# A change to a kernel

A Trainium2 kernel in Tile. Each change is traced through the code before it is run; then its result is given, and at the end why.

## The reference

~~~python
import math
import jax, jax.numpy as jnp
from jax import lax
import numpy as np
D_MODEL = 2048
BATCH = 1
SEQ = 512
DEPTH = 1
CONV_WIDTH = D_MODEL // 2
ATTN_WIDTH = D_MODEL - CONV_WIDTH
DIFF_HEAD_DIM = 64
V_HEAD_DIM = 2 * DIFF_HEAD_DIM
N_DIFF_HEADS = ATTN_WIDTH // V_HEAD_DIM
CONV_KERNEL = 31
D_FF = -(-8 * D_MODEL // (3 * 256)) * 256
IN_WIDTH = 2 * CONV_WIDTH + 3 * ATTN_WIDTH
Q_BLOCK = 128
EPS = 1e-6
LN_EPS = 1e-5
kernel_name = "hymba_conformer_conv_diff_attn_swiglu"
def rmsnorm(x, g):
    xf = x.astype(jnp.float32)
    y = xf * lax.rsqrt(jnp.mean(xf * xf, axis=-1, keepdims=True) + EPS)
    return (y * g.astype(jnp.float32)).astype(x.dtype)
def conformer_conv(u, w_dw, b_dw, ln_g, ln_b):
    a, gate = jnp.split(u, 2, axis=-1)
    h = a * jax.nn.sigmoid(gate)
    h = jnp.pad(h, ((0, 0), (CONV_KERNEL - 1, 0), (0, 0)))
    h = lax.conv_general_dilated(
        h, w_dw[:, None, :], window_strides=(1,), padding='VALID',
        dimension_numbers=('NWC', 'WIO', 'NWC'),
        feature_group_count=CONV_WIDTH) + b_dw
    hf = h.astype(jnp.float32)
    mu = jnp.mean(hf, axis=-1, keepdims=True)
    var = jnp.mean(jnp.square(hf - mu), axis=-1, keepdims=True)
    hf = (hf - mu) * lax.rsqrt(var + LN_EPS) * ln_g.astype(jnp.float32) + ln_b.astype(jnp.float32)
    return jax.nn.silu(hf).astype(u.dtype)
def diff_attention(q, k, v, lam):
    seq = q.shape[1]
    scale = DIFF_HEAD_DIM ** -0.5
    outs = []
    for i in range(seq // Q_BLOCK):
        q0 = i * Q_BLOCK
        kend = q0 + Q_BLOCK
        qb = q[:, q0:kend]
        kb = k[:, :kend]
        vb = v[:, :kend]
        s = jnp.einsum('bqhcd,bkhcd->bhcqk', qb, kb).astype(jnp.float32) * scale
        qpos = q0 + jnp.arange(Q_BLOCK)[:, None]
        kpos = jnp.arange(kend)[None, :]
        s = jnp.where(kpos <= qpos, s, -jnp.inf)
        p = jax.nn.softmax(s, axis=-1)
        a = p[:, :, 0] - lam * p[:, :, 1]
        outs.append(jnp.einsum('bhqk,bkhd->bqhd', a.astype(v.dtype), vb))
    return jnp.concatenate(outs, axis=1)
def setup_inputs(seed: int = 0) -> dict:
    key = jax.random.key(seed)
    ks = jax.random.split(key, 20)
    f32 = jnp.float32
    nrm = lambda k, shape, s: jax.random.normal(k, shape, f32) * s
    return {
        "x": nrm(ks[0], (BATCH, SEQ, D_MODEL), 1.0),
        "norm1_g": 1.0 + nrm(ks[1], (DEPTH, D_MODEL), 0.02),
        "w_in": nrm(ks[2], (DEPTH, D_MODEL, IN_WIDTH), D_MODEL ** -0.5),
        "conv_w": nrm(ks[3], (DEPTH, CONV_KERNEL, CONV_WIDTH), CONV_KERNEL ** -0.5),
        "conv_b": nrm(ks[4], (DEPTH, CONV_WIDTH), 0.02),
        "conv_ln_g": 1.0 + nrm(ks[5], (DEPTH, CONV_WIDTH), 0.02),
        "conv_ln_b": nrm(ks[6], (DEPTH, CONV_WIDTH), 0.02),
        "lam_q1": nrm(ks[7], (DEPTH, DIFF_HEAD_DIM), 0.1),
        "lam_k1": nrm(ks[8], (DEPTH, DIFF_HEAD_DIM), 0.1),
        "lam_q2": nrm(ks[9], (DEPTH, DIFF_HEAD_DIM), 0.1),
        "lam_k2": nrm(ks[10], (DEPTH, DIFF_HEAD_DIM), 0.1),
        "subln_g": 1.0 + nrm(ks[11], (DEPTH, V_HEAD_DIM), 0.02),
        "w_out": nrm(ks[12], (DEPTH, D_MODEL, D_MODEL), D_MODEL ** -0.5),
        "norm2_g": 1.0 + nrm(ks[13], (DEPTH, D_MODEL), 0.02),
        "w_gate": nrm(ks[14], (DEPTH, D_MODEL, D_FF), D_MODEL ** -0.5),
        "w_up": nrm(ks[15], (DEPTH, D_MODEL, D_FF), D_MODEL ** -0.5),
        "w_down": nrm(ks[16], (DEPTH, D_FF, D_MODEL), D_FF ** -0.5),
        "final_g": 1.0 + nrm(ks[17], (D_MODEL,), 0.02),
    }
def reference(x, norm1_g, w_in, conv_w, conv_b, conv_ln_g, conv_ln_b,
              lam_q1, lam_k1, lam_q2, lam_k2, subln_g, w_out, norm2_g,
              w_gate, w_up, w_down, final_g):
    B, S, _ = x.shape
    c2 = 2 * CONV_WIDTH
    for l in range(DEPTH):
        lam_init = 0.8 - 0.6 * math.exp(-0.3 * l)
        h = rmsnorm(x, norm1_g[l])
        z = h @ w_in[l]
        u_conv = z[..., :c2]
        q = z[..., c2:c2 + ATTN_WIDTH].reshape(B, S, N_DIFF_HEADS, 2, DIFF_HEAD_DIM)
        k = z[..., c2 + ATTN_WIDTH:c2 + 2 * ATTN_WIDTH].reshape(B, S, N_DIFF_HEADS, 2, DIFF_HEAD_DIM)
        v = z[..., c2 + 2 * ATTN_WIDTH:].reshape(B, S, N_DIFF_HEADS, V_HEAD_DIM)
        conv_out = conformer_conv(u_conv, conv_w[l], conv_b[l], conv_ln_g[l], conv_ln_b[l])
        lam = (jnp.exp(jnp.sum(lam_q1[l].astype(jnp.float32) * lam_k1[l].astype(jnp.float32)))
               - jnp.exp(jnp.sum(lam_q2[l].astype(jnp.float32) * lam_k2[l].astype(jnp.float32)))
               + lam_init)
        o = diff_attention(q, k, v, lam)
        o = rmsnorm(o, subln_g[l]) * (1.0 - lam_init)
        attn_out = o.reshape(B, S, ATTN_WIDTH)
        mix = jnp.concatenate([conv_out, attn_out], axis=-1) @ w_out[l]
        x = x + mix
        h = rmsnorm(x, norm2_g[l])
        x = x + (jax.nn.silu(h @ w_gate[l]) * (h @ w_up[l])) @ w_down[l]
    return rmsnorm(x, final_g)
_first_inputs = setup_inputs
def setup_inputs(seed=0):
    import zlib
    import numpy as np
    out = dict(_first_inputs(seed))
    spreads = {}
    factors = {'norm1_g': 2.815,
     'conv_b': 3.78,
     'conv_ln_g': 5.96,
     'conv_ln_b': 6.963,
     'lam_k1': 3.034,
     'lam_q2': 7.799,
     'lam_k2': 8.0,
     'subln_g': 5.166,
     'norm2_g': 4.402,
     'final_g': 2.836}
    for name, (base, spread) in spreads.items():
        noise = np.random.default_rng([zlib.crc32(name.encode()), seed]).standard_normal(out[name].shape)
        drawn = base * np.exp(spread * noise) if base else spread * noise
        out[name] = __import__('jax').numpy.asarray(drawn.astype(out[name].dtype))
    for name, factor in factors.items():
        out[name] = (out[name] * factor).astype(out[name].dtype)
    return out
_narrow_inputs = setup_inputs
def setup_inputs(seed=0):
    out = dict(_narrow_inputs(seed))
    wider = {'conv_ln_g': 3.1,
     'lam_q1': 12.0,
     'lam_k1': 12.0,
     'lam_k2': 3.31,
     'subln_g': 3.07,
     'final_g': 3.18}
    for name, times in wider.items():
        mean = out[name].mean()
        out[name] = (mean + times * (out[name] - mean)).astype(out[name].dtype)
    return out
_drawn_inputs = setup_inputs
def setup_inputs(seed=0):
    import zlib
    import numpy as np
    out = dict(_drawn_inputs(seed))
    spreads = {}
    factors = {}
    for name, (base, spread) in spreads.items():
        noise = np.random.default_rng([zlib.crc32(name.encode()), seed]).standard_normal(out[name].shape)
        drawn = base * np.exp(spread * noise) if base else spread * noise
        out[name] = __import__('jax').numpy.asarray(drawn.astype(out[name].dtype))
    for name, factor in factors.items():
        out[name] = (out[name] * factor).astype(out[name].dtype)
    return out
~~~

## The kernel

This version passes the check below. Lines that stand in the diff are not repeated here, as marked.

~~~python
from collections import defaultdict, deque
from contextlib import ExitStack
import concourse.bass as bass
import concourse.tile as tile
from concourse import mybir
from concourse.masks import make_identity, make_causal_mask
from concourse._compat import with_exitstack
F32 = mybir.dt.float32
F32R = mybir.dt.float32r
BF16 = mybir.dt.bfloat16
I32 = mybir.dt.int32
AF = mybir.ActivationFunctionType
ALU = mybir.AluOpType
AX = mybir.AxisListType
P = 128
S = 512
TB = S // P
D = 2048
KT = D // P
CW = 1024
CT = CW // P
CK = 31
NH = 8
HD = 64
DFF = 5632
NPAIR = DFF // 256
EPS = 1e-6
# ... lines 28 to 38 stand in the diff
    regB = ctx.enter_context(tc.tile_pool(name="regB", bufs=1))
    wts = ctx.enter_context(tc.tile_pool(name="wts", bufs=1))
    small = ctx.enter_context(tc.tile_pool(name="small", bufs=2))
    ps = ctx.enter_context(tc.tile_pool(name="ps", bufs=1, space=bass.MemoryType.PSUM))
    def r32(ap):
        return ap.bitcast(F32)
    def mm_bank():
        return ps.tile([P, 512], F32, tag="mm", bufs=5, name="mm")
    def s_bank():
        return ps.tile([P, 512], F32, tag="s", bufs=2, name="s")
    def t_bank():
        return ps.tile([P, 512], F32, tag="t", bufs=1, name="t")
    def slotB(i, dt=F32):
        return regB.tile([P, 512], dt, tag=f"b{i}", name=f"b{i}")
    def slotA(i, dt=F32R):
        return regA.tile([P, 512], dt, tag=f"a{i}", name=f"a{i}")
    pp = const.tile([P, NPAR], F32, name="pp")
    nc.sync.dma_start(pp, par)
    ident = const.tile([P, P], F32, name="ident")
    make_identity(nc, ident)
    identb = const.tile([P, P], BF16, name="identb")
    make_identity(nc, identb)
    maskb = const.tile([P, P], BF16, name="maskb")
# ... lines 62 to 73 stand in the diff
        y0 = small.tile([P, n], I32, name=f"ny{n}", tag=f"ny{n}")
        nc.vector.tensor_scalar(y0, h, -1.0, float(0x5F3759DF), op0=ALU.mult, op1=ALU.add)
        cur = y0.bitcast(F32)
        for it in range(3):
            t = small.tile([P, n], F32, name=f"nt{n}", tag=f"nt{n}")
            nc.vector.scalar_tensor_tensor(t, cur, -0.5, cur, op0=ALU.mult, op1=ALU.mult)
            t2 = small.tile([P, n], F32, name=f"nu{n}", tag=f"nu{n}")
            nc.vector.tensor_tensor(t2, t, ms, op=ALU.mult)
            nxt = y if it == 2 else small.tile([P, n], F32, name=f"nz{n}", tag=f"nz{n}")
            nc.vector.scalar_tensor_tensor(nxt, t2, 1.5, cur, op0=ALU.add, op1=ALU.mult)
            cur = nxt
    def row_broadcast(dst, rt, diag):
        d3 = diag.rearrange("p (b t) -> p b t", b=TB)
        nc.vector.tensor_tensor(
            d3,
            ident.unsqueeze(1).to_broadcast([P, TB, P]),
            rt.unsqueeze(2).to_broadcast([P, TB, P]),
            op=ALU.mult,
        )
        b = t_bank()
        nc.tensor.matmul(b, lhsT=ones, rhs=diag, start=True, stop=True)
        nc.scalar.copy(dst, b)
    def rstd_from_colsums(ssum, ones_col, eps, rt):
        b = t_bank()
        for tb in range(TB):
            nc.tensor.matmul(
                b[:, tb : tb + 1], lhsT=ssum[:, tb * P : (tb + 1) * P], rhs=ones_col, start=True, stop=True
            )
# ... lines 102 to 107 stand in the diff
    def load(src):
        t = wts.tile([P, 1024], F32, tag="raw", bufs=3, name="raw")
        nc.sync.dma_start(t, src)
        return t
    def split_w(t):
        wh = wts.tile([P, 1024], F32R, tag="wh", bufs=3, name="wh")
# ... lines 114 to 127 stand in the diff
            for s in range(2):
                def run(wh, wl, kc=kc, s=s):
                    h3 = wh.rearrange("p (k c) -> p k c", k=4)
# ... lines 131 to 199 stand in the diff
        def post(accs):
            for i in range(2):
                ct = 2 * g + i
                av = slotB(36 + 2 * (g % 2) + i)
                gv = slotB(24 + i)
                nc.vector.tensor_tensor(av, accs[i], rB[0], op=ALU.mult)
                nc.vector.tensor_tensor(gv, accs[2 + i], rB[0], op=ALU.mult)
                nc.scalar.activation(gv, gv, AF.Sigmoid)
                nc.vector.tensor_tensor(av, av, gv, op=ALU.mult)
                cacc[ct] = slotB(ct)
                def tap(d, ct=ct, h=av):
                    j = CK - 1 - d
                    w = pp[:, C_CW + ct * CK + j : C_CW + ct * CK + j + 1]
                    c = cacc[ct]
                    if d == 0:
                        b = pp[:, C_CB + ct : C_CB + ct + 1]
                        nc.vector.tensor_scalar(c, h, w, b, op0=ALU.mult, op1=ALU.add)
                    else:
                        nc.vector.scalar_tensor_tensor(c[:, d:], h[:, : S - d], w, c[:, d:], op0=ALU.mult, op1=ALU.add)
# ... lines 219 to 261 stand in the diff
        nc.vector.scalar_tensor_tensor(cacc[ct], cacc[ct], g, lnr[0], op0=ALU.mult, op1=ALU.mult)
# ... lines 263 to 272 stand in the diff
        ex = small.tile([P, 2], F32, name="lex", tag="lex", bufs=1)
        nc.scalar.activation(ex, sm, AF.Exp)
        nc.vector.tensor_tensor(lam, ex[:, 0:1], ex[:, 1:2], op=ALU.subtract)
        nc.vector.tensor_scalar(lam, lam, LAM_INIT, None, op0=ALU.add)
    vt = {}
    attn = [None] * NH
    def v_post(half):
        def post(accs):
            for tb in range(TB):
                vt[half, tb] = slotB(16 + half * TB + tb)
                nc.scalar.activation(vt[half, tb], accs[tb], AF.Copy, scale=rt1[:, tb : tb + 1])
        return post
    qk = {}
    def qk_post(g):
        def post(accs):
            for i in range(2):
                for j in range(2):
                    t = slotB(24 + 4 * (g % 2) + 2 * j + i)
                    nc.vector.tensor_tensor(t, accs[2 * j + i], rB[0], op=ALU.mult)
                    qk[2 * g + i, j] = t
        return post
    class Head:
        pass
    heads = [Head() for _ in range(NH)]
    def scores(h, qb):
        H = heads[h]
        q, k = qk[h, 0], qk[h, 1]
        kend = (qb + 1) * P
        sb = []
        for c in range(2):
            b = s_bank()
            rows = slice(c * HD, (c + 1) * HD)
            nc.tensor.matmul(b[:, :kend], lhsT=q[rows, qb * P : kend], rhs=k[rows, :kend], start=True, stop=False)
            nc.tensor.matmul(b[:, qb * P : kend], lhsT=identb, rhs=maskb, start=False, stop=True)
            sb.append(b)
        scale = HD**-0.5
        p = []
        sums = small.tile([P, 2], F32, name="sums", tag="sums", bufs=3)
        for c in range(2):
            m = small.tile([P, 1], F32, name="m", tag="m", bufs=4)
            nc.vector.tensor_reduce(m, sb[c][:, :kend], axis=AX.X, op=ALU.max)
            nm = small.tile([P, 1], F32, name="nm", tag="nm", bufs=4)
            nc.vector.tensor_scalar(nm, m, -scale, None, op0=ALU.mult)
            t = slotB(32 + 2 * (qb % 2) + c)
            nc.scalar.activation(t[:, :kend], sb[c][:, :kend], AF.Exp, bias=nm, scale=scale, accum_out=sums[:, c : c + 1])
            p.append(t)
        rs = small.tile([P, 2], F32, name="rs", tag="rs", bufs=3)
        nc.vector.reciprocal(rs, sums)
        r2 = small.tile([P, 1], F32, name="r2", tag="r2", bufs=3)
        nc.vector.tensor_tensor(r2, rs[:, 1:2], lam, op=ALU.mult)
        nc.vector.tensor_scalar(p[1][:, :kend], p[1][:, :kend], r2, None, op0=ALU.mult)
        nc.vector.scalar_tensor_tensor(
            p[0][:, :kend], p[0][:, :kend], rs[:, 0:1], p[1][:, :kend], op0=ALU.mult, op1=ALU.subtract
        )
        H.a = getattr(H, "a", {})
        H.a[qb] = p[0]
    def transpose_a(h, qb):
        H = heads[h]
        b = t_bank()
        for kb in range(qb + 1):
            nc.tensor.transpose(b[:, kb * P : (kb + 1) * P], H.a[qb][:, kb * P : (kb + 1) * P], ident)
        aT = slotB(36 + qb % 2)
        nc.scalar.copy(aT[:, : (qb + 1) * P], b[:, : (qb + 1) * P])
        H.aT = getattr(H, "aT", {})
        H.aT[qb] = aT
    def attend(h, qb):
        H = heads[h]
        b = t_bank()
        half, col = divmod(h, 4)
        for kb in range(qb + 1):
            nc.tensor.matmul(
                b[:, :P],
                lhsT=H.aT[qb][:, kb * P : (kb + 1) * P],
                rhs=vt[half, kb][:, col * P : (col + 1) * P],
                start=kb == 0,
                stop=kb == qb,
            )
        if qb == 0:
# ... lines 351 to 358 stand in the diff
            rt = small.tile([P, TB], F32, name="rto", tag="rto")
            rsqrt_newton(rt, ms, TB)
            o3 = H.o.rearrange("p (b d) -> p b d", b=TB)
            nc.vector.tensor_tensor(o3, o3, rt.unsqueeze(2).to_broadcast([P, TB, P]), op=ALU.mult)
    def transpose_o(h):
        H = heads[h]
        b = t_bank()
        for qb in range(TB):
            nc.tensor.transpose(b[:, qb * P : (qb + 1) * P], H.o[:, qb * P : (qb + 1) * P], ident)
        attn[h] = slotB(8 + h)
        nc.vector.tensor_scalar(attn[h], b, pp[:, C_SG : C_SG + 1], 1.0 - LAM_INIT, op0=ALU.mult, op1=ALU.mult)
    def mix_split(kt):
        src = cacc[kt] if kt < CT else attn[kt - CT]
# ... lines 372 to 418 stand in the diff
        def post(accs):
            gs, us = [], []
            for i in range(2):
                g = slotA(24 + i, F32)
                u = slotA(26 + i, F32)
                nc.vector.tensor_tensor(g, accs[i], rB[1], op=ALU.mult)
                nc.vector.tensor_tensor(u, accs[2 + i], rB[1], op=ALU.mult)
                nc.scalar.activation(g, g, AF.Silu)
                gs.append(g)
                us.append(u)
            for i in range(2):
                nc.vector.tensor_tensor(us[i], us[i], gs[i], op=ALU.mult)
                hidh[slot + i] = slotA(slot + i)
                hidl[slot + i] = slotA(12 + slot + i)
                split(hidh[slot + i], hidl[slot + i], us[i])
# ... lines 434 to 446 stand in the diff
        per = 1 if g < 3 else 2
        for u in range(8):
            h, qb = 2 * g + u // TB, u % TB
            n = end + u // per
            at[n].append(lambda h=h, qb=qb: scores(h, qb))
            at[n + 1].append(lambda h=h, qb=qb: transpose_a(h, qb))
# ... lines 453 to 468 stand in the diff
                lambda kc, s, pr=pair0 + i: w_gu[s][pr, kc], h2h, h2l, gu_post(pair0 + i, 2 * i)
# ... lines 470 to 507 stand in the diff
        run(*halves[i])
        if post is not None:
            post()
        budget = 3.2
        while bg and budget > 0:
            c, f = bg.popleft()
# ... lines 514 to 554 stand in the diff
    x = f["x"][0]
    w_in = f["w_in"][0]
    def pairs(w):
        n = w.shape[1] // 256
        return w.reshape(4, 4, P, n, 256).transpose(3, 0, 2, 1, 4).reshape(n, 4, P, 1024)
    def blocks(w):
        n, m = w.shape[0] // 256, w.shape[1] // 512
        return w.reshape(n, 2, P, m, 512).transpose(3, 0, 2, 1, 4).reshape(m, n, P, 1024)
    conv = np.stack([pairs(w_in[:, :CW]), pairs(w_in[:, CW : 2 * CW])], axis=2)
    qk = np.stack([pairs(w_in[:, 2 * CW : 3 * CW]), pairs(w_in[:, 3 * CW : 4 * CW])], axis=2)
    col = lambda v: v.reshape(-1, P).T
# ... lines 566 to 579 stand in the diff
        "w_out": blocks(f["w_out"][0]),
        "w_gate": pairs(f["w_gate"][0]),
        "w_up": pairs(f["w_up"][0]),
# ... lines 583 to 589 stand in the diff
    import concourse.bacc as _bacc
    import concourse.tile as _tile
    from concourse import mybir as _mybir
    from concourse.bass_utils import run_bass_kernel_spmd as _run
    nc = _bacc.Bacc("TRN2", target_bir_lowering=False, num_devices=1)
    arrays = _layout(inputs)
    ap = {
# ... lines 597 to 607 stand in the diff
~~~

## The check

Each version is built for the chip and then run in the instruction-level simulator with its race detector on. The run must end, and the outputs must be finite and agree with the reference within bounds. A version can fail by a data race, a semaphore race, a deadlock, NaN or inf, wrong values, a read of memory that it has not written, or a refusal by the build. The simulator fills memory that was never written with NaN and refuses most reads of bytes that still belong to an earlier tile. Tile gives a tile its slot at its first write; tiles of one tag take their slots in the order in which the code first writes them, while other ready work may be reordered; a deadlock over slots is found when the kernel is built.

## Change 1, to the kernel above

~~~diff
--- before.py
+++ after.py
@@ -28,11 +28,12 @@
 LN_EPS = 1e-5
 LAM_INIT = 0.8 - 0.6
 NEG = -1e30
-FF_BLOCKS = [6, 5, 5, 5, 1]
-C_G1, C_G2, C_CB, C_LG, C_LB, C_SG, C_CW = 0, 16, 32, 40, 48, 56, 57
+FF_BLOCKS = [5, 5, 5, 5, 2]
+MIX0 = 80
+C_G1, C_G2, C_GF, C_CB, C_LG, C_LB, C_SG, C_CW = 0, 16, 32, 48, 56, 64, 72, 73
 NPAR = C_CW + CT * CK
 @with_exitstack
-def decoder_layer(ctx: ExitStack, tc, x, xT, w_in, w_out, w_gu, w_dn, par, lamv, final_g, out):
+def decoder_layer(ctx: ExitStack, tc, xT, w_in, w_out, w_gu, w_dn, par, lamv, out):
     nc = tc.nc
     const = ctx.enter_context(tc.tile_pool(name="const", bufs=1))
     regA = ctx.enter_context(tc.tile_pool(name="regA", bufs=1))
@@ -62,12 +63,20 @@
     make_causal_mask(nc, maskb, mask_val=NEG)
     ones = const.tile([P, P], F32, name="ones")
     nc.vector.memset(ones, 1.0)
-    ones_cw = const.tile([P, P], F32, name="ones_cw")
+    ones_cw = const.tile([P, 1], F32, name="ones_cw")
     nc.vector.memset(ones_cw, 1.0 / CW)
+    warm = const.tile([P, 1], F32, name="warm")
+    nc.scalar.activation(warm, ones[:, :1], AF.Square)
+    eps_t = const.tile([P, 1], F32, name="eps_t")
+    nc.vector.memset(eps_t, EPS)
     ones_d = const.tile([P, 1], F32, name="ones_d")
     nc.vector.memset(ones_d, 1.0 / D)
     rB = [const.tile([P, S], F32, name=f"rB{i}", tag="rB") for i in range(1)] + [None]
     rt1 = const.tile([P, TB], F32, name="rt1")
+    def sq_tile():
+        return wts.tile([P, S], F32, tag="sq", bufs=1, name="sq")
+    def sum_tile():
+        return wts.tile([P, S], F32, tag="sum", bufs=1, name="sum")
     def rsqrt_newton(y, ms, n):
         h = small.tile([P, n], I32, name=f"nh{n}", tag=f"nh{n}")
         nc.vector.tensor_scalar(h, ms.bitcast(I32), 1, None, op0=ALU.logical_shift_right)
@@ -102,6 +111,15 @@
         ms = small.tile([P, TB], F32, name="ms", tag="ms")
         nc.vector.tensor_scalar(ms, b[:, :TB], eps, None, op0=ALU.add)
         rsqrt_newton(rt, ms, TB)
+    def add_square(eng, acc, src):
+        if acc is None:
+            new = sum_tile()
+            nc.scalar.activation(new, src, AF.Square)
+            return new
+        sq = sq_tile()
+        nc.scalar.activation(sq, src, AF.Square)
+        eng.tensor_tensor(acc, acc, sq, op=ALU.add)
+        return acc
     def split(hi, lo, src):
         nc.scalar.copy(hi, src)
         nc.vector.tensor_tensor(lo, src, r32(hi), op=ALU.subtract)
@@ -114,14 +132,16 @@
         wl = wts.tile([P, 1024], F32R, tag="wl", bufs=3, name="wl")
         split(wh, wl, t)
         return wh, wl
-    def mm3(acc, ah, al, bh, bl, stationary, first, last):
-        if stationary == "a":
-            nc.tensor.matmul(acc, lhsT=ah, rhs=bh, start=first, stop=False)
-            nc.tensor.matmul(acc, lhsT=ah, rhs=bl, start=False, stop=False)
-            nc.tensor.matmul(acc, lhsT=al, rhs=bh, start=False, stop=last)
+    def mm3(acc, ah, al, bh, bl, first, last):
+        nc.tensor.matmul(acc, lhsT=ah, rhs=bh, start=first, stop=False)
+        nc.tensor.matmul(acc, lhsT=ah, rhs=bl, start=False, stop=False)
+        nc.tensor.matmul(acc, lhsT=al, rhs=bh, start=False, stop=last)
     steps = []
     at = defaultdict(list)
     bg = deque()
+    now = [0]
+    def later(n, f):
+        at[now[0] + n].append(f)
     def feature_group(src, hi, lo, post):
         accs = []
         for kc in range(4):
@@ -131,69 +151,64 @@
                     l3 = wl.rearrange("p (k c) -> p k c", k=4)
                     if kc == 0:
                         accs.extend([mm_bank(), mm_bank()])
-                    for c in range(2):
-                        for k in range(4):
-                            kt = kc * 4 + k
-                            mm3(
-                                accs[s * 2 + c],
-                                h3[:, k, c * P : (c + 1) * P],
-                                l3[:, k, c * P : (c + 1) * P],
-                                hi[kt],
-                                lo[kt],
-                                "a",
-                                kt == 0,
-                                kt == KT - 1,
-                            )
+                    order = [(c, k) for c in range(2) for k in range(4)]
+                    if kc == 0:
+                        order.sort(key=lambda ck: ck[1])
+                    for c, k in order:
+                        kt = kc * 4 + k
+                        cut = slice(c * P, (c + 1) * P)
+                        mm3(
+                            accs[s * 2 + c], h3[:, k, cut], l3[:, k, cut], hi[kt], lo[kt], kt == 0, kt == KT - 1
+                        )
                 last = kc == 3 and s == 1
                 steps.append((src(kc, s), run, (lambda: post(accs)) if last else None))
-    def token_group(src, n, hi, lo, post):
+    def block_group(src, n, hi, lo, post, tokens):
         accs = []
         for kc in range(n):
             def run(wh, wl, kc=kc):
                 h3 = wh.rearrange("p (k c) -> p k c", k=2)
                 l3 = wl.rearrange("p (k c) -> p k c", k=2)
                 if kc == 0:
-                    accs.extend(mm_bank() for _ in range(TB))
-                for tb in range(TB):
+                    accs.extend(mm_bank() for _ in range(4))
+                for i in range(4):
+                    cut = slice(i * P, (i + 1) * P)
                     for k in range(2):
                         kt = kc * 2 + k
-                        mm3(
-                            accs[tb],
-                            hi[kt][:, tb * P : (tb + 1) * P],
-                            lo[kt][:, tb * P : (tb + 1) * P],
-                            h3[:, k],
-                            l3[:, k],
-                            "a",
-                            kt == 0,
-                            kt == 2 * n - 1,
-                        )
+                        if tokens:
+                            ops = hi[kt][:, cut], lo[kt][:, cut], h3[:, k], l3[:, k]
+                        else:
+                            ops = h3[:, k, cut], l3[:, k, cut], hi[kt], lo[kt]
+                        mm3(accs[i], *ops, kt == 0, kt == 2 * n - 1)
             steps.append((src(kc), run, (lambda: post(accs)) if kc == n - 1 else None))
     xh = [None] * KT
     xl = [None] * KT
     mixh = [None] * KT
     mixl = [None] * KT
     ssum1 = [None]
-    def load_xT(c):
-        t = load(xT[c])
-        for k in range(2):
-            kt = 2 * c + k
-            src = t[:, k * S : (k + 1) * S]
-            g = pp[:, C_G1 + kt : C_G1 + kt + 1]
-            xh[kt] = slotA(kt)
-            xl[kt] = slotA(16 + kt)
-            nc.scalar.activation(xh[kt], src, AF.Copy, scale=g)
-            nc.vector.scalar_tensor_tensor(xl[kt], src, g, r32(xh[kt]), op0=ALU.mult, op1=ALU.subtract)
-            sq = slotB(40 + kt % 4)
-            nc.scalar.activation(sq, src, AF.Square)
-            if kt == 0:
-                ssum1[0] = sq
-            else:
-                new = slotB(44 + kt % 2)
-                nc.gpsimd.tensor_tensor(new, ssum1[0], sq, op=ALU.add)
-                ssum1[0] = new
+    b = t_bank()
+    for n in range(6):
+        nc.tensor.matmul(b[:, :P], lhsT=ones, rhs=ones, start=True, stop=True)
+    xraw = [None] * KT
+    def load_xT(kt):
+        xraw[kt] = slotB(kt)
+        nc.sync.dma_start(xraw[kt], xT[kt])
+    def split_xT(kt):
+        g = pp[:, C_G1 + kt : C_G1 + kt + 1]
+        xh[kt] = slotA(kt)
+        xl[kt] = slotA(16 + kt)
+        nc.scalar.activation(xh[kt], xraw[kt], AF.Copy, scale=g)
+        nc.vector.scalar_tensor_tensor(xl[kt], xraw[kt], g, r32(xh[kt]), op0=ALU.mult, op1=ALU.subtract)
+    def square_xT(kt):
+        t = xraw[kt]
+        nc.scalar.activation(t, t, AF.Square)
+        if kt == 1:
+            ssum1[0] = sum_tile()
+        if kt >= 1:
+            prev = xraw[0] if kt == 1 else ssum1[0]
+            nc.gpsimd.tensor_tensor(ssum1[0], prev, t, op=ALU.add)
     def finish_rms1():
         rstd_from_colsums(ssum1[0], ones_d, EPS, rt1)
-        row_broadcast(rB[0], rt1, slotB(46))
+        later(1, lambda: row_broadcast(rB[0], rt1, sq_tile()))
     cacc = [None] * CT
     csum = [None]
     def conv_post(g):
@@ -219,43 +234,38 @@
                 for j in range(CK):
                     bg.append((0.6, lambda j=j, tap=tap: tap(j)))
                 def add_sum(ct=ct):
-                    if ct == 0:
-                        csum[0] = cacc[0]
-                    else:
-                        new = slotB(44 + ct % 2)
-                        nc.gpsimd.tensor_tensor(new, csum[0], cacc[ct], op=ALU.add)
-                        csum[0] = new
+                    if ct == 1:
+                        csum[0] = sum_tile()
+                    if ct >= 1:
+                        prev = cacc[0] if ct == 1 else csum[0]
+                        nc.gpsimd.tensor_tensor(csum[0], prev, cacc[ct], op=ALU.add)
                 bg.append((0.0, add_sum))
             if g == 3:
-                bg.append((0.0, ln_mean))
+                bg.append((0.0, lambda: later(2, ln_mean)))
         return post
     lnm = [None]
     lnr = [None]
     def ln_mean():
         b = t_bank()
-        nc.tensor.matmul(b, lhsT=ones_cw, rhs=csum[0], start=True, stop=True)
+        nc.tensor.matmul(b, lhsT=ones, rhs=csum[0], start=True, stop=True)
         lnm[0] = slotB(46)
-        nc.scalar.copy(lnm[0], b)
+        nc.scalar.activation(lnm[0], b, AF.Copy, scale=1.0 / CW)
+        csum[0] = None
         for ct in range(CT):
             bg.append((0.6, lambda ct=ct: ln_center(ct)))
-        bg.append((1.5, ln_rstd))
+        bg.append((0.0, lambda: later(2, ln_rstd)))
+    def ln_center(ct):
+        nc.vector.tensor_tensor(cacc[ct], cacc[ct], lnm[0], op=ALU.subtract)
+        csum[0] = add_square(nc.gpsimd, csum[0], cacc[ct])
+    def ln_rstd():
+        rt = small.tile([P, TB], F32, name="rtln", tag="rtln")
+        rstd_from_colsums(csum[0], ones_cw, LN_EPS, rt)
+        later(1, lambda: ln_scale(rt))
+    def ln_scale(rt):
+        lnr[0] = slotB(47)
+        row_broadcast(lnr[0], rt, sq_tile())
         for ct in range(CT):
             bg.append((0.6, lambda ct=ct: ln_out(ct)))
-    def ln_center(ct):
-        nc.vector.tensor_tensor(cacc[ct], cacc[ct], lnm[0], op=ALU.subtract)
-        sq = slotB(40 + ct % 4)
-        nc.scalar.activation(sq, cacc[ct], AF.Square)
-        if ct == 0:
-            csum[0] = sq
-        else:
-            new = slotB(44 + ct % 2)
-            nc.gpsimd.tensor_tensor(new, csum[0], sq, op=ALU.add)
-            csum[0] = new
-    def ln_rstd():
-        rt = small.tile([P, TB], F32, name="rtln", tag="rtln")
-        rstd_from_colsums(csum[0], ones_cw[:, :1], LN_EPS, rt)
-        lnr[0] = slotB(47)
-        row_broadcast(lnr[0], rt, slotB(46))
     def ln_out(ct):
         g = pp[:, C_LG + ct : C_LG + ct + 1]
         b = pp[:, C_LB + ct : C_LB + ct + 1]
@@ -263,10 +273,10 @@
         nc.scalar.activation(cacc[ct], cacc[ct], AF.Silu, bias=b)
     lam = const.tile([P, 1], F32, name="lam")
     def compute_lam():
-        lv = small.tile([P, 4 * HD], F32, name="lv", tag="lv", bufs=1)
+        lv = slotB(30)[:, : 4 * HD]
         nc.sync.dma_start(lv, lamv.partition_broadcast(P))
         l4 = lv.rearrange("p (a b d) -> p a b d", a=2, b=2)
-        pr = small.tile([P, 2, HD], F32, name="lpr", tag="lpr", bufs=1)
+        pr = slotB(31)[:, : 2 * HD].rearrange("p (a d) -> p a d", a=2)
         nc.vector.tensor_tensor(pr, l4[:, :, 0], l4[:, :, 1], op=ALU.mult)
         sm = small.tile([P, 2], F32, name="lsm", tag="lsm", bufs=1)
         nc.vector.tensor_reduce(sm, pr, axis=AX.X, op=ALU.add)
@@ -351,8 +361,8 @@
             H.o = slotB(38 + h % 2)
             H.oss = small.tile([P, TB], F32, name="oss", tag="oss", bufs=2)
         nc.vector.tensor_copy(H.o[:, qb * P : (qb + 1) * P], b[:, :P])
-        junk = wts.tile([P, 512], F32, name="junk2", tag="junk", bufs=1)
-        nc.scalar.activation(junk[:, :P], b[:, :P], AF.Square, accum_out=H.oss[:, qb : qb + 1])
+        junk = wts.tile([P, P], F32, name="junk", tag="junk", bufs=1)
+        nc.scalar.activation(junk, b[:, :P], AF.Square, accum_out=H.oss[:, qb : qb + 1])
         if qb == TB - 1:
             ms = small.tile([P, TB], F32, name="ms", tag="ms")
             nc.vector.tensor_scalar(ms, H.oss, 1.0 / P, EPS, op0=ALU.mult, op1=ALU.add)
@@ -372,47 +382,37 @@
         mixh[kt] = slotA(kt)
         mixl[kt] = slotA(16 + kt)
         split(mixh[kt], mixl[kt], src)
-    xres = {}
-    ss2 = const.tile([P, TB, 4], F32, name="ss2")
+    xres = [None] * KT
+    ssum2 = [None]
     h2h = [None] * KT
     h2l = [None] * KT
     def load_xres(cb):
-        for tb in range(TB):
-            xres[tb, cb] = slotB(32 + (8 + 4 * cb + tb) % 16)
-            nc.sync.dma_start(xres[tb, cb], x[tb * P : (tb + 1) * P, cb * 512 : (cb + 1) * 512])
-    def wout_post(cb, base):
+        for f in range(4):
+            kt = cb * 4 + f
+            xres[kt] = slotB(32 + (8 + kt) % 16)
+            nc.sync.dma_start(xres[kt], xT[kt])
+    def wout_post(cb):
         def post(accs):
-            for tb in range(TB):
-                r = xres[tb, cb]
-                nc.vector.tensor_tensor(r, accs[tb], r, op=ALU.add)
-                junk = wts.tile([P, 512], F32, name="junk2", tag="junk", bufs=1)
-                nc.scalar.activation(junk, r, AF.Square, accum_out=ss2[:, tb, cb : cb + 1])
             for f in range(4):
-                at[base + f].append(lambda f=f: transpose_x2(cb, f))
+                kt = cb * 4 + f
+                r = xres[kt]
+                nc.vector.tensor_tensor(r, accs[f], r, op=ALU.add)
+                g = pp[:, C_G2 + kt : C_G2 + kt + 1]
+                h2h[kt] = slotB(kt, F32R)
+                h2l[kt] = slotB(16 + kt, F32R)
+                nc.scalar.activation(h2h[kt], r, AF.Copy, scale=g)
+                nc.vector.scalar_tensor_tensor(h2l[kt], r, g, r32(h2h[kt]), op0=ALU.mult, op1=ALU.subtract)
+                ssum2[0] = add_square(nc.vector, ssum2[0], r)
             if cb == 3:
-                at[base + 4].append(finish_rms2)
+                later(2, finish_rms2)
         return post
-    def transpose_x2(cb, f):
-        kt = cb * 4 + f
-        b = s_bank()
-        for tb in range(TB):
-            nc.tensor.transpose(b[:, tb * P : (tb + 1) * P], xres[tb, cb][:, f * P : (f + 1) * P], ident)
-        g = pp[:, C_G2 + kt : C_G2 + kt + 1]
-        h2h[kt] = slotB(kt, F32R)
-        h2l[kt] = slotB(16 + kt, F32R)
-        nc.scalar.activation(h2h[kt], b, AF.Copy, scale=g)
-        nc.vector.scalar_tensor_tensor(h2l[kt], b, g, r32(h2h[kt]), op0=ALU.mult, op1=ALU.subtract)
-    def rms_newton(rt, ss, n):
-        ms = small.tile([P, n], F32, name=f"msr{n}", tag=f"msr{n}")
-        nc.vector.tensor_scalar(ms, ss, 1.0 / D, EPS, op0=ALU.mult, op1=ALU.add)
-        rsqrt_newton(rt, ms, n)
     def finish_rms2():
-        s4 = small.tile([P, TB], F32, name="s4", tag="s4")
-        nc.vector.tensor_reduce(s4, ss2, axis=AX.X, op=ALU.add)
         rt = small.tile([P, TB], F32, name="rt2", tag="rt2")
-        rms_newton(rt, s4, TB)
+        rstd_from_colsums(ssum2[0], ones_d, EPS, rt)
+        later(1, lambda: rB2(rt))
+    def rB2(rt):
         rB[1] = const.tile([P, S], F32, name="rB1", tag="rB")
-        row_broadcast(rB[1], rt, slotA(24, F32))
+        row_broadcast(rB[1], rt, sq_tile())
     hidh = {}
     hidl = {}
     def gu_post(pair, slot):
@@ -434,13 +434,14 @@
         return post
     def dn_post(cb):
         def post(accs):
-            for tb in range(TB):
-                nc.vector.tensor_tensor(xres[tb, cb], accs[tb], xres[tb, cb], op=ALU.add)
+            for f in range(4):
+                r = xres[cb * 4 + f]
+                nc.vector.tensor_tensor(r, accs[f], r, op=ALU.add)
         return post
     for g in range(4):
         feature_group(lambda kc, s, g=g: w_in[0][g, kc, s], xh, xl, conv_post(g))
-    token_group(lambda kc: w_in[1][0, kc], 8, xh, xl, v_post(0))
-    token_group(lambda kc: w_in[1][1, kc], 8, xh, xl, v_post(1))
+    block_group(lambda kc: w_in[1][0, kc], 8, xh, xl, v_post(0), True)
+    block_group(lambda kc: w_in[1][1, kc], 8, xh, xl, v_post(1), True)
     for g in range(4):
         feature_group(lambda kc, s, g=g: w_in[2][g, kc, s], xh, xl, qk_post(g))
         end = len(steps)
@@ -453,16 +454,16 @@
             at[n + 2].append(lambda h=h, qb=qb: attend(h, qb))
             if qb == TB - 1:
                 at[n + 3].append(lambda h=h: transpose_o(h))
-                if h >= 6:
-                    at[n + 3].append(lambda h=h: mix_split(CT + h))
+                if h >= 4:
+                    at[max(n + 3, MIX0)].append(lambda h=h: mix_split(CT + h))
     n0 = len(steps)
-    for kt in range(KT - 2):
-        at[n0 - 2 + kt // 3].append(lambda kt=kt: mix_split(kt))
+    assert n0 == MIX0
+    for kt in range(CT + 4):
+        at[n0 - 6 + 2 * (kt // 4) + kt % 4 // 2].append(lambda kt=kt: mix_split(kt))
     for cb in range(4):
         at[n0 + 8 * cb].append(lambda cb=cb: load_xres(cb))
-        token_group(lambda kc, cb=cb: w_out[cb, kc], 8, mixh, mixl, wout_post(cb, n0 + 8 * cb + 8))
+        block_group(lambda kc, cb=cb: w_out[cb, kc], 8, mixh, mixl, wout_post(cb), False)
     pair0 = 0
-    tail_pairs = FF_BLOCKS[-1]
     for n_pairs in FF_BLOCKS:
         for i in range(n_pairs):
             feature_group(
@@ -470,38 +471,60 @@
             )
         if pair0 + n_pairs < NPAIR:
             for cb in range(4):
-                token_group(
-                    lambda kc, cb=cb, p0=pair0: w_dn[p0 + kc, cb], n_pairs, hidh, hidl, dn_post(cb)
+                block_group(
+                    lambda kc, cb=cb, p0=pair0: w_dn[p0 + kc, cb], n_pairs, hidh, hidl, dn_post(cb), False
                 )
         pair0 += n_pairs
     n_main = len(steps)
     LOAD_AHEAD, SPLIT_AHEAD = 3, 2
+    TAIL = FF_BLOCKS[-1]
     raws, halves = {}, {}
-    def ensure(i):
-        for j in range(len(raws), min(i + LOAD_AHEAD + 1, len(steps))):
-            raws[j] = load(steps[j][0])
-        for j in range(len(halves), min(i + SPLIT_AHEAD + 1, len(steps))):
-            halves[j] = split_w(raws[j])
-    for c in range(2):
-        load_xT(c)
-    raws[0] = load(steps[0][0])
-    halves[0] = split_w(raws[0])
-    for c in range(2, 4):
-        load_xT(c)
-    raws[1] = load(steps[1][0])
-    halves[1] = split_w(raws[1])
-    for c in range(4, 8):
-        load_xT(c)
+    srcs = [step[0] for step in steps]
+    srcs += [w_dn[NPAIR - TAIL + p, cb] for cb in range(4) for p in range(TAIL)]
+    def ensure(i, cut=True):
+        for j in range(len(raws), min(i + LOAD_AHEAD + 1, len(srcs))):
+            raws[j] = load(srcs[j])
+        if cut:
+            for j in range(len(halves), min(i + SPLIT_AHEAD + 1, len(srcs))):
+                halves[j] = split_w(raws[j])
+    for n in range(2):
+        load_xT(2 * n)
+        raw = wts.tile([P, 1024], F32, tag="raw", bufs=3, name="raw")
+        wh = wts.tile([P, 1024], F32R, tag="wh", bufs=3, name="wh")
+        wl = wts.tile([P, 1024], F32R, tag="wl", bufs=3, name="wl")
+        for half in range(2):
+            cut = slice(half * 512, (half + 1) * 512)
+            nc.sync.dma_start(raw[:, cut], steps[n][0][:, cut])
+            if half == 0:
+                load_xT(2 * n + 1)
+        raws[n], halves[n] = raw, (wh, wl)
+    for n in range(2):
+        wh, wl = halves[n]
+        for half in range(2):
+            cut = slice(half * 512, (half + 1) * 512)
+            if n == 0:
+                split_xT(2 * half)
+            split(wh[:, cut], wl[:, cut], raws[n][:, cut])
+            if n == 0:
+                split_xT(2 * half + 1)
+    for kt in range(4, 8):
+        load_xT(kt)
+        split_xT(kt)
+    raws[2] = load(steps[2][0])
+    for kt in range(8, 12):
+        load_xT(kt)
+    raws[3] = load(steps[3][0])
+    for kt in range(12, KT):
+        load_xT(kt)
+    at[1].append(lambda: [split_xT(kt) for kt in range(8, 12)])
+    at[2].append(lambda: [split_xT(kt) for kt in range(12, 16)])
+    for n in range(4):
+        at[1 + n].append(lambda n=n: [square_xT(kt) for kt in range(4 * n, 4 * n + 4)])
+    at[6].append(finish_rms1)
     compute_lam()
-    fg = []
     for i in range(n_main):
+        now[0] = i
         ensure(i)
-        if i == 4:
-            finish_rms1()
-        if i == n_main - 40:
-            for cb in range(4):
-                fg.append(slotA(28 + cb, F32))
-                nc.sync.dma_start(fg[cb], final_g[cb * 512 : (cb + 1) * 512].partition_broadcast(P))
         for f in at.pop(i, []):
             f()
         _, run, post = steps[i]
@@ -514,41 +537,116 @@
             f()
             budget -= c
     assert not bg and not at, (len(bg), list(at))
-    tails = []
-    for cb in range(4):
-        t = load(w_dn[NPAIR - 1, cb])
+    HS = S // 2
+    LATE = 4
+    POOL_OUT = (2, 5)
+    keep = tc.keep_in_program_order
+    warm2 = small.tile([P, 1], F32, name="warm2", tag="warm2")
+    sqs = [[sum_tile()], [sq_tile()]]
+    tails = {}
+    def half_slice(half):
+        return slice(half * HS, (half + 1) * HS)
+    def tail_weights(cb):
+        for p in range(TAIL):
+            n = n_main + TAIL * cb + p
+            if cb == 0:
+                ensure(n - SPLIT_AHEAD)
+                wh, wl = (t.rearrange("p (k c) -> p k c", k=2) for t in halves[n])
+                tails.update({(cb, 2 * p + k): (wh[:, k], wl[:, k]) for k in range(2)})
+                continue
+            for k in range(2):
+                b = 8 * (cb - 1) + 4 * p + 2 * k
+                wh, wl = slotB(b, F32R), slotB(b + 1, F32R)
+                split(wh, wl, raws[n][:, k * 512 : (k + 1) * 512])
+                tails[cb, 2 * p + k] = wh, wl
+    def products(half, kt):
+        cut = half_slice(half)
+        cb, f = divmod(kt, 4)
+        c = slice(f * P, (f + 1) * P)
+        acc = mm_bank()
+        for k in range(2 * TAIL):
+            wh, wl = tails[cb, k]
+            mm3(acc[:, :HS], wh[:, c], wl[:, c], hidh[k][:, cut], hidl[k][:, cut], k == 0, k == 2 * TAIL - 1)
+        r = xres[kt][:, cut]
+        keep(nc.vector.tensor_tensor(r, acc[:, :HS], r, op=ALU.add))
+        sq = sqs[half][0][:, :HS] if kt == 0 else slotB(24 + kt % 8)[:, :HS]
+        keep(nc.scalar.activation(sq, r, AF.Square))
+        if kt >= KT - LATE:
+            sqs[half].append(sq)
+        elif kt > 0:
+            total = sqs[half][0][:, :HS]
+            keep(nc.gpsimd.tensor_tensor(total, total, sq, op=ALU.add))
+        if kt // 2 in POOL_OUT:
+            keep(nc.scalar.activation(r, r, AF.Copy, scale=pp[:, C_GF + kt : C_GF + kt + 1]))
+    stats = [None, None]
+    def finish(half):
+        stat = t_bank()
+        for n, t in enumerate(sqs[half]):
+            for b in range(2):
+                nc.tensor.matmul(
+                    stat[:, b : b + 1],
+                    lhsT=t[:, b * P : (b + 1) * P],
+                    rhs=ones_d,
+                    start=n == 0 and b == 0,
+                    stop=n == LATE and b == 1,
+                )
+        f = [small.tile([P, 2], F32, name=f"fin{n}", tag=f"fin{n}") for n in range(5)]
+        keep(nc.scalar.activation(f[0], stat[:, :2], AF.Sqrt, bias=eps_t))
+        keep(nc.vector.tensor_scalar(f[1], stat[:, :2], EPS, -0.5, op0=ALU.add, op1=ALU.mult))
+        keep(nc.vector.reciprocal(f[2], f[0]))
+        keep(nc.vector.tensor_tensor(f[3], f[1], f[2], op=ALU.mult))
+        keep(nc.vector.tensor_tensor(f[3], f[3], f[2], op=ALU.mult))
+        keep(nc.vector.scalar_tensor_tensor(f[4], f[3], 1.5, f[2], op0=ALU.add, op1=ALU.mult))
+        diag = slotA(24 + half, F32)[:, :HS]
+        keep(
+            nc.vector.tensor_tensor(
+                diag.rearrange("p (b t) -> p b t", b=2),
+                ident.unsqueeze(1).to_broadcast([P, 2, P]),
+                f[4].unsqueeze(2).to_broadcast([P, 2, P]),
+                op=ALU.mult,
+            )
+        )
+        stats[half] = diag
+    rbs = [None, None]
+    def spread(half):
+        b = s_bank()
+        nc.tensor.matmul(b[:, :HS], lhsT=ones, rhs=stats[half], start=True, stop=True)
+        rb = slotA(26 + half, F32)[:, :HS]
+        keep(nc.scalar.copy(rb, b[:, :HS]))
+        rbs[half] = b[:, :HS], rb
+    def outputs(half, n):
+        cut = half_slice(half)
+        y = slotA((16 if half else 4) + n, F32)
         for k in range(2):
-            wh, wl = slotB(4 * cb + 2 * k, F32R), slotB(4 * cb + 2 * k + 1, F32R)
-            split(wh, wl, t[:, k * 512 : (k + 1) * 512])
-            tails.append((wh, wl))
-    for tb in range(TB):
-        fs = small.tile([P, 4], F32, name="fs", tag="fs", bufs=2)
-        for cb in range(4):
-            acc = mm_bank()
-            for k in range(2):
-                mm3(
-                    acc,
-                    hidh[k][:, tb * P : (tb + 1) * P],
-                    hidl[k][:, tb * P : (tb + 1) * P],
-                    *tails[2 * cb + k],
-                    "a",
-                    k == 0,
-                    k == 1,
-                )
-            r = xres[tb, cb]
-            nc.vector.tensor_tensor(r, acc, r, op=ALU.add)
-            junk = wts.tile([P, 512], F32, name="junk2", tag="junk", bufs=1)
-            nc.scalar.activation(junk, r, AF.Square, accum_out=fs[:, cb : cb + 1])
-        s1 = small.tile([P, 1], F32, name="s1", tag="s1", bufs=2)
-        nc.vector.tensor_reduce(s1, fs, axis=AX.X, op=ALU.add)
-        rt = small.tile([P, 1], F32, name="rtf", tag="rtf", bufs=2)
-        rms_newton(rt, s1, 1)
-        for cb in range(4):
-            r = xres[tb, cb]
-            nc.vector.scalar_tensor_tensor(
-                r, r, rt, fg[cb], op0=ALU.mult, op1=ALU.mult
-            )
-            nc.sync.dma_start(out[tb * P : (tb + 1) * P, cb * 512 : (cb + 1) * 512], r)
+            kt = 2 * n + k
+            yk = y[:, k * HS : (k + 1) * HS]
+            if n in POOL_OUT:
+                keep(nc.gpsimd.tensor_tensor(yk, xres[kt][:, cut], rbs[half][1], op=ALU.mult))
+            else:
+                g = pp[:, C_GF + kt : C_GF + kt + 1]
+                keep(nc.vector.scalar_tensor_tensor(yk, xres[kt][:, cut], g, rbs[half][0], op0=ALU.mult, op1=ALU.mult))
+        nc.sync.dma_start(out[half, n], y)
+    for kt in range(KT):
+        if kt % 4 == 0:
+            if kt == 0:
+                tail_weights(0)
+                keep(nc.scalar.activation(warm2, eps_t, AF.Sqrt))
+            if kt < 12:
+                ensure(n_main + TAIL * (kt // 4 + 1) + TAIL - 1 - LOAD_AHEAD, False)
+                tail_weights(kt // 4 + 1)
+        products(0, kt)
+    for kt in range(KT):
+        products(1, kt)
+        if kt == 1:
+            finish(0)
+        if kt == 3:
+            spread(0)
+        if kt >= 4 and kt % 3 != 0:
+            outputs(0, (kt - 4) * 2 // 3)
+    finish(1)
+    spread(1)
+    for n in range(8):
+        outputs(1, n)
 def _layout(i):
     import numpy as np
     f = {k: np.asarray(v) for k, v in i.items()}
@@ -566,14 +664,13 @@
     cw = f["conv_w"][0].T.reshape(CT, P, CK).transpose(1, 0, 2).reshape(P, CT * CK)
     par = np.concatenate(
         [
-            col(f["norm1_g"][0]), col(f["norm2_g"][0]), col(f["conv_b"][0]), col(f["conv_ln_g"][0]),
+            col(f["norm1_g"][0]), col(f["norm2_g"][0]), col(f["final_g"]), col(f["conv_b"][0]), col(f["conv_ln_g"][0]),
             col(f["conv_ln_b"][0]), col(f["subln_g"][0]), cw,
         ],
         axis=1,
     )
     arrays = {
-        "x": x,
-        "xT": x.T.reshape(8, 2, P, S).transpose(0, 2, 1, 3).reshape(8, P, 1024),
+        "xT": x.T.reshape(KT, P, S),
         "w_conv": conv,
         "w_v": blocks(w_in[:, 4 * CW :]),
         "w_qk": qk,
@@ -583,7 +680,6 @@
         "w_down": blocks(f["w_down"][0]).transpose(1, 0, 2, 3),
         "par": par,
         "lamv": np.concatenate([f[k][0] for k in ("lam_q1", "lam_k1", "lam_q2", "lam_k2")]),
-        "final_g": f["final_g"],
     }
     return {k: np.ascontiguousarray(v) for k, v in arrays.items()}
 def kernel(**inputs):
@@ -597,11 +693,12 @@
         k: nc.dram_tensor(f"{k}_dram", a.shape, _mybir.dt.from_np(a.dtype), kind="ExternalInput").ap()
         for k, a in arrays.items()
     }
-    out = nc.dram_tensor("out_dram", (S, D), F32, kind="ExternalOutput").ap()
+    out = nc.dram_tensor("out_dram", (2, 8, P, 512), F32, kind="ExternalOutput").ap()
     with _tile.TileContext(nc) as tc:
         decoder_layer(
-            tc, ap["x"], ap["xT"], (ap["w_conv"], ap["w_v"], ap["w_qk"]), ap["w_out"],
-            (ap["w_gate"], ap["w_up"]), ap["w_down"], ap["par"], ap["lamv"], ap["final_g"], out,
+            tc, ap["xT"], (ap["w_conv"], ap["w_v"], ap["w_qk"]), ap["w_out"],
+            (ap["w_gate"], ap["w_up"]), ap["w_down"], ap["par"], ap["lamv"], out,
         )
     r = _run(nc, [{f"{k}_dram": a for k, a in arrays.items()}], core_ids=[0])
-    return r.results[0]["out_dram"].reshape(1, S, D)
+    y = r.results[0]["out_dram"].reshape(2, 8, P, 2, S // 2)
+    return y.transpose(0, 4, 1, 3, 2).reshape(1, S, D)
~~~

### Trace

**Step 1. The diff, in order.**
- Constants: `FF_BLOCKS`, `MIX0`, new `C_GF`; the inputs `x` and `final_g` are dropped.
- `ones_cw` shrinks to one column; `warm`, `eps_t` and the tags `sq` and `sum` (one slot each) are added.
- `add_square`, `later` and `block_group` (both orientations) are added.
- xT is loaded into `b0`..`b15`, split, then squared in place. A warm-up matmul goes to bank `t`.
- The layer-norm chain is deferred through `later`. `compute_lam` borrows `b30`/`b31`.
- w_out, w_down and the residual become feature-major. The mix splits are rescheduled.
- New prologue, tail, parameter columns, output shape and host reshape.

**Step 2. Parameter columns and FF blocks.** g1 is 0..15, g2 16..31, gf 32..47, cb 48, lg 56, lb 64, sg 72, cw 73. `_layout` concatenates in that order. The blocks sum to 5·4+2 = 22 = `NPAIR`. Five pairs use hidh `a0`..`a9` and hidl `a12`..`a21`, with no overlap.

**Step 3. Is SBUF overrun?** regB is 48·2048 = 98304 and regA 32·2048 = 65536. wts is 36864+2048+2048+512 = 41472. const is about 5.1 KB, small about 1.8 KB at 32 bytes a tile. The total is near 212160, against the roughly 208 KiB (212992) the Trainium skill's SBUF page calls usable. The old version, added the same way, is near 211904. It fits, narrowly.

**Step 4. Are xh and xl written before use?** The prologue splits 0..3 in the weight loop and 4..7 after it. `at[1]` splits 8..11, used from step 4; `at[2]` splits 12..15, used from step 6. The in-place squares run at steps 1..4, each batch after its splits: `square_xT(12..15)` is at step 4, its split at step 2. At kt 1 the pool engine reads `xraw[0]`, already squared at kt 0. `finish_rms1` at 6 queues the broadcast for 7. `for f in at.pop(i, [])` runs before that step's post, so `rB[0]` exists for `conv_post(0)`.

**Step 5. Can the one-slot `sum` and `sq` deadlock?** The rms1 sum is last read at step 6; `add_sum` takes a new one at ct 1, after step 7. Six taps run a step, so 248 taps end near step 48. `ln_mean` reads csum two steps later, and only then does `ln_center(0)` open another sum. Each `sq` is consumed by its add before the next is written. `ln_scale` takes `sq` after the last centre. ssum2 starts at step 87. No holder needs its successor, so no cycle appears. Scaling holds: `ones` with 1/CW on the copy, `ones_cw` for the variance.

**Step 6. Do the mix splits overwrite live xh?** Step counts are 32+16+32 = 80, meeting the assert. The last qk group is 72..79: kc 0 at 72 and 73, so kt 0..3 at 74 and 75 follow; kt 4..7 at 76 and 77 follow kc 1; kt 8..11 at 78 and 79 follow kc 2; kt 12..15 wait for step 80 or later. Head 3's `transpose_o` is at 74, its split at 79. Head 7's split is at 86, and w_out reads kt 15 at 87. In order.

**Step 7. The feature-major residual.** With `tokens` False, lhsT is a weight block [128, 128] and rhs `mixh[kt]` [128, 512], giving features by tokens, which matches `xT[kt]`. xres slots 40..47, then 32..39, load at steps 80, 88, 96 and 104, after the attention slots are finished. `finish_rms2` lands at 113 and `rB2` at 114, before the first `gu_post` at 119.

**Step 8. Tail weights.** The last `ensure` leaves halves to n_main+1 and raws to n_main+2. `tail_weights(0)` needs exactly those halves. At kt 0 `ensure(n_main, False)` loads +3, at kt 4 +4 and +5, at kt 8 +6 and +7; each reuses a raw already split. `b0`..`b23` held h2h and h2l, dead after n_main-1.

**Step 9. Statistics.** `start=n == 0 and b == 0` clears the bank's bits, so column 1's first matmul overwrites and both columns then accumulate five terms. The PSUM page permits this: only the first matmul issued there needs the clearing flag, and the columns are disjoint. f4 is (1.5 − 0.5·x·y²)·y, a correct refinement. Half 1 reuses `b28` at kt 4, after `finish(0)` at kt 1.

**Step 10. Output engines.** The GpSimd product reads `rbs[half][1]`, an SBUF copy, so it avoids PSUM, which that engine cannot reach. The vector form has one PSUM input. Both are legal.

**Step 11. Does half 0 emit every n?** The code is `if kt >= 4 and kt % 3 != 0: outputs(0, (kt - 4) * 2 // 3)`. Admitted kt are 4, 5, 7, 8, 10, 11, 13, 14. By hand:
- kt 4: 0//3 = 0
- kt 5: 2//3 = 0
- kt 7: 6//3 = 2
- kt 8: 8//3 = 2
- kt 10: 12//3 = 4
- kt 11: 14//3 = 4
- kt 13: 18//3 = 6
- kt 14: 20//3 = 6

So n is 0, 0, 2, 2, 4, 4, 6, 6. Eight calls cover four values. `nc.sync.dma_start(out[half, n], y)` never addresses `out[0, 1]`, `out[0, 3]`, `out[0, 5]` or `out[0, 7]`. Half 1 uses `for n in range(8)` and cannot fill them, since its index is `out[1, n]`.

**Step 12. Does the repetition race?** The second `outputs(0, 0)` needs slot `a4` again, whose release waits for the first store's read, and Tile tracks the access. Both write the same values. Nothing here hangs.

**Step 13. What do the missing blocks hold?** No other line writes `out`. Four [128, 512] blocks of the DRAM output, features of the odd pairs for tokens 0..255, are never written. Memory never written is filled with NaN, and the host reads the whole tensor through the reshape.

**Step 14. Weighing.** Build, slots and ordering close on the printed lines. The fault in step 11 holds on every schedule: a quarter of the result is left unwritten. The run should end and the output should hold NaN. If the output buffer were zeroed instead, the failure would be wrong values, the second choice.

Verdict before the run: it produces NaN or inf (chance of passing: 3 in 100).

### Result

The version produced NaN or inf.

~~~text
output 0 (1, 512, 2048): relative error nan (under 2e-2 is asked for); farthest at (0, 0, 256): nan for 0.5748217105865479; 262144 of 1048576 elements are not finite
~~~

## Trying a fix

Step 11 found this fault. The four unwritten blocks `out[0, 1]`, `out[0, 3]`, `out[0, 5]` and `out[0, 7]` hold 4·128·512 = 262144 elements, the message's count, and (0, 0, 256) is token 0, first feature of `out[0, 1]`. The index must give each n once.

~~~diff
--- before.py
+++ after.py
@@ -643,5 +643,5 @@
             spread(0)
         if kt >= 4 and kt % 3 != 0:
-            outputs(0, (kt - 4) * 2 // 3)
+            outputs(0, ((kt - 4) * 2 + 1) // 3)
     finish(1)
     spread(1)
~~~

For kt 4, 5, 7, 8, 10, 11, 13 and 14 the numerators are 1, 3, 7, 9, 13, 15, 19 and 21, so n runs 0 to 7 once each. The odd calls newly use `a5`, `a7`, `a9` and `a11`, clear of the live `a0` to `a3` and `a12` to `a15`. Call n = 5 reads columns scaled in `products(0, 10)` and `products(0, 11)`. The message shows every other element finite, but a wrong value elsewhere could have been hidden by the NaN. Chance of passing: 93 in 100.

The patched version passed the check.

The run confirms the cure: with each n from 0 to 7 given once, every block of half 0 is stored and all values agree with the reference (the patched version was not run on a chip). The patch changes only the index, keeps the admitted trips and their interleaving with half 1, and gives up nothing. The values that the NaN might have hidden are within bounds too. The other printed store loop, `for n in range(8)`, needs no mending.

## Why change 1 failed

The rule that decides the case is the check's own: memory that was never written is filled with NaN, and the outputs must be finite. Before the change, `for tb in range(TB):` with `for cb in range(4):` around the store named each output block once, with no computed index between. A chip would be harmed too: by the code, no instruction stores a quarter of the result, so the host would read whatever bytes lay there (not run).

The trace in hindsight. Step 11 decided it, by running the index for all eight admitted trips; steps 12 and 13 drew the right consequence.

Step 3's sums are a little off. It says small is "about 1.8 KB at 32 bytes a tile", but the printed tags make 51 tiles, 1632 bytes. Its "near 212160" recounts to 212032, still below 212992, and the old version's "near 211904" recounts to 211744, so its conclusion holds.

The result settles step 14's alternative: NaN appeared, not wrong finite values. The patched version keeps every other printed line, so the pool space, one-slot `sum` and `sq`, tail slots and statistics of steps 3 to 10 passed there in the build and the simulator.

To carry over. When a loop that stores output blocks is interleaved into another loop through a computed index, list the index for every admitted trip and check that each block of the output tensor is stored.
